# A change to a kernel

A Trainium2 kernel in raw Bass. Each change is traced through the code before it is run; then its result is given, and at the end why.

## The inputs

From the reference program:

~~~python
D_MODEL = 2048
BATCH = 1
SEQ = 256
DEPTH = 2
CHUNK = 64
N_MIXERS = 3
NORM_EPS = 1e-6
NEG = -1e30
D_FF = -(-8 * D_MODEL // (3 * 256)) * 256
CONV_WIDTH = 31
MLA_HEADS = D_MODEL // 128
Q_LORA_RANK = 512
KV_LORA_RANK = 512
QK_NOPE_DIM = 128
QK_ROPE_DIM = 64
V_HEAD_DIM = 128
MLA_ROPE_THETA = 10000.0
Q_BLOCK = 128
SWA_HEAD_DIM = 64
SWA_HEADS = D_MODEL // SWA_HEAD_DIM
SWA_KV_HEADS = SWA_HEADS // 8
WINDOW = 128
WINDOW_CHUNKS = WINDOW // CHUNK
SWA_ROPE_THETA = 150000.0
N_CONV_LAYERS = len(range(0, DEPTH, N_MIXERS))
N_MLA_LAYERS = len(range(1, DEPTH, N_MIXERS))
N_SWA_LAYERS = len(range(2, DEPTH, N_MIXERS))
kernel_name = 'hybrid_chunk_causal_conv_mla_swa_encoder'
~~~

The reference program's inputs, by name, type and shape:

~~~text
x: float32 [1, 256, 2048]
positions: int32 [1, 256]
attn_norm_g: float32 [2, 2048]
ffn_norm_g: float32 [2, 2048]
final_norm_g: float32 [2048]
conv_w_pw1: float32 [1, 2048, 4096]
conv_b_pw1: float32 [1, 4096]
conv_w_dw: float32 [1, 31, 2048]
conv_b_dw: float32 [1, 2048]
conv_ln_g: float32 [1, 2048]
conv_ln_b: float32 [1, 2048]
conv_w_pw2: float32 [1, 2048, 2048]
conv_b_pw2: float32 [1, 2048]
mla_w_dq: float32 [1, 2048, 512]
mla_q_norm_g: float32 [1, 512]
mla_w_uq: float32 [1, 512, 3072]
mla_w_dkv: float32 [1, 2048, 576]
mla_kv_norm_g: float32 [1, 512]
mla_w_ukv: float32 [1, 512, 4096]
mla_w_o: float32 [1, 2048, 2048]
swa_w_qkv: float32 [0, 2048, 2560]
swa_b_qkv: float32 [0, 2560]
swa_sinks: float32 [0, 32]
swa_w_o: float32 [0, 2048, 2048]
swa_b_o: float32 [0, 2048]
ffn_w_gate: float32 [2, 2048, 5632]
ffn_w_up: float32 [2, 2048, 5632]
ffn_w_down: float32 [2, 5632, 2048]
~~~

## The kernel

This version passes the check below. Parts that the changes do not touch are left out, as marked.

~~~python
from contextlib import ExitStack
import numpy as np
import concourse.bass as bass
from concourse import mybir
from concourse.alu_op_type import AluOpType as ALU
F32 = mybir.dt.float32
F32R = mybir.dt.float32r
I32 = mybir.dt.int32
ACT = mybir.ActivationFunctionType
AX = mybir.AxisListType
P = 128
D = 2048
S = 256
TT = S // P
KT = D // P
DFF = 5632
CH = 512
GK = 4
KG = KT // GK
RING = 4
LANDED = 64
EPS = 1e-6
TAPS = 31
HALO = TAPS - 1
# ... lines 25 to 34 stand in the diff
VD = 128
LORA = 512
LT = LORA // P
QH = NOPE + ROPE
KVH = NOPE + VD
# ... lines 40 to 43 left out
G_PW1 = 0
G_PW2 = G_PW1 + 2 * CC * KG
G_FFN0 = G_PW2 + CC * KG
G_DQ = G_FFN0 + 3 * FC * KG
G_DKV = G_DQ + KG
G_KR = G_DKV + KG
# ... lines 50 to 56 stand in the diff
TWO_PI = 2 * PI_DIGITS / 10 ** 59
TURN_BITS = 12
TURN_PIECES = 5
def turn_pieces():
    q = 10 ** 59 * 2 ** (TURN_BITS * TURN_PIECES) // (2 * PI_DIGITS)
    out = []
    for j in range(TURN_PIECES):
        shift = TURN_BITS * (TURN_PIECES - 1 - j)
        out.append(float(((q >> shift) & (2 ** TURN_BITS - 1)) * 2.0 ** (shift - TURN_BITS * TURN_PIECES)))
    return out
def encoder(nc, x, positions, attn_norm_g, ffn_norm_g, final_norm_g, conv_w_pw1, conv_b_pw1, conv_w_dw,
# ... lines 68 to 70 left out
    with ctx:
        def sb(name, shape, dt=F32):
            return ctx.enter_context(nc.sbuf_tensor(name, shape, dt))
        def sem(name):
            return ctx.enter_context(nc.semaphore(name))
# ... lines 76 to 89 stand in the diff
        vec_col = sb("vec_col", [P, R_ALL])
        bias1_col = sb("bias1_col", [P, 2 * KT])
        rlat = sb("rlat", [P, 2])
        rcomb = sb("rcomb", [P, 2])
        ssq = sb("ssq", [P, TT, CC])
        cosT = sb("cosT", [P, S])
        sinT = sb("sinT", [P, S])
        freq = sb("freq", [P, 1])
# ... lines 98 to 100 left out
        bn = sb("bn", [P, TT, HALVES, 6])
# ... lines 102 to 106 left out
        ps = ctx.enter_context(nc.psum_tensor("ps", [P, 8, 512], F32))
        vec_row = scratch[0:R_ALL, 1024:1024 + P]
        bias1_row = scratch[0:2 * KT, 1024 + P:1024 + 2 * P]
        tap_row = scratch[0:4 * TAPS, 1024 + 2 * P:1024 + 6 * P].rearrange("p (q c) -> p q c", q=4)
        ang, a_top, a_low, frac, turns, whole, pos_f, pos_i = [scratch[:, S * n:S * n + S] for n in range(8)]
        vbuf = scratch[:, 0:CM * (S + HALO)].rearrange("p (m s) -> p m s", m=CM)
# ... lines 113 to 128 stand in the diff
        ff_h = scratch[:, 1024:2048].rearrange("p (t f) -> p t f", t=TT)
        qT = scratch[:, 0:512].rearrange("p (a s) -> p a s", a=2)
        kT = scratch[:, 512:1024].rearrange("p (a s) -> p a s", a=2)
        v_sb = scratch[:, 1024:1536].rearrange("p (t f) -> p t f", t=TT)
# ... lines 133 to 149 left out
        def hi32(ap):
            return ap.bitcast(F32)
        x_in = [sem(f"x_in{t}") for t in range(TT)]
        warm = sem("warm")
        small_in = sem("small_in")
        bias2_in = sem("bias2_in")
# ... lines 156 to 162 stand in the diff
        vec_t = sem("vec_t")
        vec_done = sem("vec_done")
        chain = sem("chain")
        turn_ready = sem("turn_ready")
        rope_ready = sem("rope_ready")
        sq_act = sem("sq_act")
        rstd_ready = sem("rstd_ready")
# ... lines 170 to 175 stand in the diff
        glu_done = sem("glu_done")
        conv_step = sem("conv_step")
        diag_done = sem("diag_done")
        row_done = sem("row_done")
        conv_tr = sem("conv_tr")
        z_done = sem("z_done")
        z_sig_done = sem("z_sig_done")
        z_act_done = sem("z_act_done")
        out_added = sem("out_added")
# ... lines 185 to 193 left out
        pos_in = sem("pos_in")
# ... lines 195 to 209 left out
        rows_act = sem("rows_act")
        rows_dve = sem("rows_dve")
        stored = sem("stored")
# ... lines 213 to 224 stand in the diff
            return [(vec_row[R_ATTN:R_ATTN + 32, :], attn_norm_g.rearrange("l (t p) -> (l t) p", p=P)),
                    (vec_row[R_FFN:R_FFN + 32, :], ffn_norm_g.rearrange("l (t p) -> (l t) p", p=P)),
                    (vec_row[R_LNG:R_LNG + KT, :], rows(conv_ln_g[0])), (vec_row[R_LNB:R_LNB + KT, :], rows(conv_ln_b[0])),
# ... lines 228 to 230 left out
                    (freq[:, :], inv_freq)]
        block = ctx.enter_context(nc.Block())
        @block.sync
# ... lines 234 to 240 stand in the diff
            def tile_rows(w, rows, cols):
                return w.rearrange("(k p) n -> p k n", p=P)[:, rows, cols]
            x_t = x[0].rearrange("(t p) d -> p t d", p=P)
            small = small_inputs()
# ... lines 245 to 274 stand in the diff
                def up(g, c, i=None, per=0):
                    base = 0 if i is None else i * CH
                    for n, w in ((0, wg), (1, wu)):
# ... lines 278 to 280 left out
                def down(g, c, i=None, per=0):
                    base = 0 if i is None else i * CH
# ... lines 283 to 316 left out
            for t in range(TT):
                sp.wait_ge(rows_dve, t + 1)
                sp.dma_start(out_t[:, t, D // 2:], ytmp[:, t, D // 2:]).then_inc(stored, 16)
            sp.wait_ge(stored, 16 * 2 * TT)
        @block.gpsimd
        def _(pool):
            pool.memset(ident[:, :], 0.0).then_inc(consts, 1)
# ... lines 324 to 348 stand in the diff
            swap2 = swap.rearrange("p (h r) -> p h r", h=2)
            pool.tensor_scalar(swap2[:, :, 0:half], eye[:, :, half:ROPE], -1.0, None, ALU.mult).then_inc(swaps, 1)
            pool.tensor_copy(swap2[:, :, half:ROPE], eye[:, :, 0:half]).then_inc(swaps, 1)
            pool.wait_ge(swaps, 2)
            for n in range(2):
                pool.tensor_copy(twice[:, ROPE * n:ROPE * n + ROPE], ident[0:ROPE, 0:ROPE]).then_inc(swaps, 1)
# ... lines 355 to 360 left out
            for idx, (n, t) in enumerate(FINAL):
                pool.wait_ge(out_added, ADDED[5] + TT * CC * (FC - 1) + idx + 1)
                pool.tensor_tensor(ytmp[:, t, CH * n:CH * n + CH], resid[:, t, CH * n:CH * n + CH],
                                   row_bc[:, CH * n:CH * n + CH], ALU.mult).then_inc(scaled_g, 1)
        @block.scalar
        def _(act):
            small = small_inputs()
            for n in range(len(small) // 2, len(small)):
                act.dma_start(*small[n]).then_inc(small_in, 16)
            act.wait_ge(consts, 2)
            act.activation(esum[:, 0:1], ident[:, 0:1], ACT.Square).then_inc(warm, 1)
            act.wait_ge(warm, 1)
# ... lines 373 to 379 stand in the diff
                act.wait_ge(x_in[0], 16)
                act.activation(ytmp[:, 0, :], resid[:, 0, :], ACT.Square, accum_out=stat[:, 0:1]).then_inc(sq_act, 1)
# ... lines 382 to 397 stand in the diff
                    if kk % 2 == 0:
                        act.wait_ge(x_tr, XT[norm] + k // 2 + 1)
                    act.activation(x_hi[:, k, :], ps[:, TBANK[norm][n] + kk // 2, S * (kk % 2):S * (kk % 2) + S],
                                   ACT.Copy, scale=vec_col[:, gain + k:gain + k + 1]).then_inc(xhi_done, 1)
            def norm(norm, gain, done=0):
                for n in range(done, CC):
                    chunk_hi(norm, n, gain)
# ... lines 405 to 469 stand in the diff
            def square(g0):
                for j in range(3):
                    hi(g0 + 4 + j)
                with act.Fori(0, CC - 1) as i:
                    for j in range(KG):
                        hi(g0 + 7 + j, i, KG)
            act.wait_ge(xlo_done, norm_counts(1) + KT)
            act.dma_start(pos_i.bitcast(I32), positions[0:1, :].to_broadcast([P, S])).then_inc(pos_in, 16)
            square(G_PW2)
            def ffn(l, g0):
                hi(g0 + 3)
                def gate_sig(used, i=None):
                    for t in range(TT):
                        act.wait_ge(group_used, val(used, i, 12))
                        act.activation(ff_sig[:, t, :], ps[:, t, :], ACT.Sigmoid,
                                       scale=rstd[:, t:t + 1]).then_inc(ff_sig_done, 1)
# ... lines 486 to 582 left out
            for idx, (n, t) in enumerate(FINAL):
# ... lines 584 to 587 left out
                if (n, t) in TILE_END:
                    act.wait_ge(scaled_g, idx + 1)
                    act.wait_ge(rstd_ready, RSTD[6] + t)
                    act.activation(ytmp[:, t, 0:D // 2], ytmp[:, t, 0:D // 2], ACT.Copy,
                                   scale=rstd[:, t:t + 1]).then_inc(rows_act, 1)
                    act.wait_ge(rows_act, t + 1)
                    act.dma_start(out_t[:, t, 0:D // 2], ytmp[:, t, 0:D // 2]).then_inc(stored, 16)
        @block.vector
        def _(dve):
            links = [0]
            def link(ins):
                links[0] += 1
                ins.then_inc(chain, 1)
                dve.wait_ge(chain, links[0])
            def lo(g, i=None, per=0):
                dve.wait_ge(hi_done, val(g + 1, i, per))
                dve.tensor_tensor(w_lo[:, g % RING, :], raw[:, g % RING, :], hi32(w_hi[:, g % RING, :]),
                                  ALU.subtract).then_inc(lo_dve, 1)
            def inv_sqrt(root=rstd, c=slice(0, TT)):
                link(dve.tensor_scalar(newton[:, c].bitcast(I32), stat[:, c].bitcast(I32), 1, None, ALU.logical_shift_right))
                link(dve.tensor_scalar(root[:, c].bitcast(I32), newton[:, c].bitcast(I32), -1.0, float(0x5F3759DF),
                                       ALU.mult, ALU.add))
                for step in range(3):
                    link(dve.scalar_tensor_tensor(newton[:, c], root[:, c], -0.5, root[:, c], ALU.mult, ALU.mult))
                    link(dve.tensor_tensor(newton[:, c], newton[:, c], stat[:, c], ALU.mult))
                    last = dve.scalar_tensor_tensor(root[:, c], newton[:, c], 1.5, root[:, c], ALU.add, ALU.mult)
# ... lines 614 to 619 left out
            def chunk_lo(norm, n, gain):
                for kk in range(GK):
                    k = GK * n + kk
                    if kk % 2 == 0:
                        dve.wait_ge(xhi_done, norm_counts(norm) + k + 2)
                    dve.scalar_tensor_tensor(x_lo[:, k, :], ps[:, TBANK[norm][n] + kk // 2, S * (kk % 2):S * (kk % 2) + S],
                                             vec_col[:, gain + k:gain + k + 1], hi32(x_hi[:, k, :]),
                                             ALU.mult, ALU.subtract).then_inc(xlo_done, 1)
# ... lines 628 to 632 left out
            def first_norm(gain):
                link(dve.tensor_tensor_reduce(out=ytmp[:, 1, 0:D // 2], in0=resid[:, 1, 0:D // 2], in1=resid[:, 1, 0:D // 2],
                                              scale=1.0, scalar=0.0, op0=ALU.mult, op1=ALU.add, accum_out=stat[:, 1:2]))
# ... lines 636 to 640 left out
                for n in range(CC):
                    dve.tensor_scalar(ytmp[:, 1, CH * n:CH * n + CH], resid[:, 1, CH * n:CH * n + CH], rstd[:, 1:2],
                                      None, ALU.mult).then_inc(y_dve, 1)
                dve.wait_ge(vec_t, 1)
                dve.tensor_copy(vec_col[:, :], ps[:, 6, 0:R_ALL]).then_inc(vec_done, 1)
# ... lines 646 to 653 stand in the diff
                dve.wait_ge(out_added, ADDED[norm])
                square_sum(norm)
# ... lines 656 to 658 left out
            dve.wait_ge(y_act, CC)
            dve.wait_ge(y_dve, CC)
# ... lines 661 to 710 stand in the diff
            link(dve.tensor_scalar(stat[:, :], mv[:, :, 1], EPS, None, ALU.add))
            link(inv_sqrt())
            dve.scalar_tensor_tensor(shift[:, :], mv[:, :, 0], -1.0, rstd[:, :], ALU.mult, ALU.mult).then_inc(rstd_ready, 1)
# ... lines 714 to 738 stand in the diff
                        if i is None:
                            cols, src = slice(0, CH), ps[:, t, :]
                        else:
# ... lines 742 to 776 stand in the diff
                    cols = slice(CH * n, CH * n + CH)
                    dve.tensor_tensor(resid[:, t, cols], resid[:, t, cols], ps[:, 4 + (2 * n + t) % 4, :],
                                      ALU.add).then_inc(out_added, 1)
                    if (n, t) in TILE_END:
# ... lines 781 to 783 left out
                        inv_sqrt(c=slice(t, t + 1)).then_inc(rstd_ready, 1)
                        dve.wait_ge(rstd_ready, RSTD[6] + t)
                        dve.wait_ge(scaled_g, idx + 1)
                        dve.tensor_scalar(ytmp[:, t, D // 2:], ytmp[:, t, D // 2:], rstd[:, t:t + 1], None,
                                          ALU.mult).then_inc(rows_dve, 1)
# ... lines 789 to 953 left out
        def _(pe):
            def w_rows(tensor, slot, cols=CH):
                return tensor[:, slot, 0:(GK * CH // cols) * cols].rearrange("p (k n) -> p k n", n=cols)
            def product(dst, pairs, first, last, skip=False):
                for n, (lhsT, rhs) in enumerate(pairs):
                    ins = pe.matmul(dst, lhsT, rhs, start=first and n == 0, stop=last and n == len(pairs) - 1,
                                    skip_group_check=skip)
                return ins
# ... lines 962 to 988 left out
            def residual_transposes(norm, n, added):
                pe.wait_ge(out_added, added + TT * (n + 1))
                for b in range(2):
                    for kk in range(2):
                        for t in range(TT):
                            k = GK * n + 2 * b + kk
                            ins = pe.transpose(ps[:, TBANK[norm][n] + b, S * kk + P * t:S * kk + P * t + P],
                                               resid[:, t, P * k:P * k + P], ident[:, :])
                    ins.then_inc(x_tr, 1)
            pe.wait_ge(small_in, 16 * 10)
            pe.wait_ge(consts, 2)
            pe.transpose(ps[:, 6, 0:R_ALL], vec_row, ident[0:R_ALL, 0:R_ALL])
            pe.transpose(ps[:, 6, P:P + 2 * KT], bias1_row, ident[0:2 * KT, 0:2 * KT])
            for q in range(4):
                ins = pe.transpose(ps[:, 7, 4 * TAPS * q:4 * TAPS * q + 4 * TAPS], tap_row[:, q, :],
# ... lines 1004 to 1062 stand in the diff
                for j in range(KG):
                    if between is not None and j == KG - 1:
                        between()
                    token_group(g0 + j, None, 0, j, [ps[:, t, :] for t in range(TT)], x_hi, x_lo, GK * j, KG,
                                x_count=x_count)
                with pe.Fori(0, CC - 1) as i:
                    dst = [ps[:, bass.ds(i * TT + TT + t, 1), :].rearrange("p b n -> p (b n)") for t in range(TT)]
                    for j in range(KG):
                        token_group(g0 + KG + j, i, KG, j, dst, x_hi, x_lo, GK * j, KG)
# ... lines 1072 to 1251 left out
            KEYS = (slice(0, P), slice(P, 2 * P), slice(2 * P, 3 * P))
# ... lines 1253 to 1269 left out
XT = {0: 0, 1: KT // 2, 2: KT, 3: 3 * KT // 2, 5: 2 * KT}
TBANK = {0: (0, 2, 4, 6), 2: (0, 2, 4, 6), 3: (2, 0, 2, 4), 5: (0, 2, 4, 6)}
# ... lines 1272 to 1295 left out
~~~

## The check

Each version is built for the chip and then run in the instruction-level simulator with its race detector on. The run must end, and the outputs must be finite and agree with the reference within bounds. A version can fail by a data race, a semaphore race, a deadlock, NaN or inf, wrong values, a read of memory that it has not written, or a refusal by the build. The simulator fills memory that was never written with NaN and refuses most reads of bytes that still belong to an earlier tile. The race detector takes semaphore waits and drains, with what follows from them, as order. Queue order serves between TensorE's matmuls and transposes, except in the row-tile case below; on another engine it does not order a compute instruction's write after an earlier compute instruction's read, whatever the distance. It also counts as data races, when nothing orders them, two engines on one PSUM bank and 32-partition quadrant, reads included; two matmuls from different row tiles of one tiling mode into one bank and quadrant; and two Pool instructions in which different Q7 cores both read or both write the same 16 partitions, the cores being counted from each operand's start partition. A wait on an engine's compute instruction covers its earlier compute instructions. Most reads of SBUF or PSUM bytes last written under another tensor's name are refused, padding included.

## Change 1, to the kernel above

~~~diff
--- before.py
+++ after.py
@@ -25,10 +25,8 @@
 CC = D // CH
 CM = CH // P
 HALVES = 2 * CC
-PE_TAPS = 3
 PE_TAPS_LAST = 14
-DIAG_MORE = 2 * (PE_TAPS_LAST - PE_TAPS) - 2 * TT - (D // P - 2 * PE_TAPS)
-DVE_STEPS = 2 * (TAPS - PE_TAPS)
+DVE_STEPS = 2 * TAPS
 HEADS = 16
 NOPE = 128
 ROPE = 64
@@ -50,7 +48,6 @@
 G_ATT = G_KR + 1
 G_WO = G_ATT + 2 * PAIRS
 G_FFN1 = G_WO + CC * KG
-POOL_LO = G_FFN0 + 3
 R_ATTN, R_FFN, R_LNG, R_LNB, R_BDW, R_QN, R_KVN = 0, 32, 64, 80, 96, 112, 116
 R_ALL = 120
 PI_DIGITS = 314159265358979323846264338327950288419716939937510582097494
@@ -76,14 +73,18 @@
         resid = sb("resid", [P, TT, D])
         ytmp = sb("ytmp", [P, TT, D])
         x_hi = sb("x_hi", [P, KT, S], F32R)
+        with nc.sbuf_tensor("x_f", [P, KT, S], F32) as x_f:
+            pass
         x_lo = sb("x_lo", [P, KT, S], F32R)
         raw = sb("raw", [P, RING, GK * CH])
         w_hi = sb("w_hi", [P, RING, GK * CH], F32R)
+        with nc.sbuf_tensor("below_diag", [P, 2, GK * CH], F32):
+            with nc.sbuf_tensor("diag_last", [P, 2, PE_TAPS_LAST, P], F32) as diag_last:
+                pass
         w_lo = sb("w_lo", [P, RING, GK * CH], F32R)
         a_hi = sb("a_hi", [P, 2, LT, S], F32R)
         a_lo = sb("a_lo", [P, 2, LT, S], F32R)
         row_bc = sb("row_bc", [P, D])
-        diag_more = sb("diag_more", [P, DIAG_MORE, P])
         scratch = sb("scratch", [P, 3584])
         ident = sb("ident", [P, P])
         tap_col = sb("tap_col", [P, TAPS, KT])
@@ -113,16 +114,6 @@
         o = CM * (S + HALO)
         acc = scratch[:, o:o + CM * S].rearrange("p (m s) -> p m s", m=CM)
         glu_sig = scratch[:, o + CM * S:o + 2 * CM * S].rearrange("p (m s) -> p m s", m=CM)
-        taps = scratch[:, o + 2 * CM * S:o + 2 * CM * S + TAPS * CM].rearrange("p (w m) -> p w m", m=CM)
-        diag = row_bc[:, 0:4 * PE_TAPS * P].rearrange("p (u w c) -> p u w c", u=4, c=P)
-        slots = [diag_more[:, w, :] for w in range(DIAG_MORE)] + \
-                [ytmp[:, t, D - P * n:D - P * n + P] for t in range(TT) for n in (1, 2)] + \
-                [row_bc[:, P * w:P * w + P] for w in range(2 * PE_TAPS, D // P)]
-        early = [slots[n * (PE_TAPS_LAST - PE_TAPS):(n + 1) * (PE_TAPS_LAST - PE_TAPS)] for n in range(2)]
-        late = [[diag[:, mm, w, :] for w in range(PE_TAPS)] for mm in range(2)]
-        diag_last = [early[mm] + late[mm] for mm in range(2)]
-        order_last = [(mm, w) for mm in range(2) for w in range(PE_TAPS_LAST - PE_TAPS)] + \
-                     [(mm, w) for mm in range(2) for w in range(PE_TAPS_LAST - PE_TAPS, PE_TAPS_LAST)]
         z_buf, z_sig, z_act = [scratch[:, 1024 * n:1024 * n + 1024].rearrange("p (b f) -> p b f", b=2)
                                for n in range(3)]
         ff_sig = scratch[:, 0:1024].rearrange("p (t f) -> p t f", t=TT)
@@ -156,7 +147,6 @@
         final_g_in = sem("final_g_in")
         raw_in = [sem(f"raw_in{n}") for n in range(RING)]
         hi_done = sem("hi_done")
-        lo_pool = sem("lo_pool")
         lo_dve = sem("lo_dve")
         group_used = sem("group_used")
         consts = sem("consts")
@@ -170,6 +160,8 @@
         y_act = sem("y_act")
         y_dve = sem("y_dve")
         x_tr = sem("x_tr")
+        xf_act = sem("xf_act")
+        xf_dve = sem("xf_dve")
         xhi_done = sem("xhi_done")
         xlo_done = sem("xlo_done")
         glu_sig_done = sem("glu_sig_done")
@@ -213,12 +205,9 @@
         def val(n0, i=None, per=0):
             return n0 if i is None else i * per + n0
         def wait_lo(eng, g, i=None, per=0):
-            if g < POOL_LO:
-                eng.wait_ge(lo_pool, val(g + 1, i, per))
-            else:
-                eng.wait_ge(lo_dve, val(g - POOL_LO + 1, i, per))
+            eng.wait_ge(lo_dve, val(g - G_PW2 + 1, i, per))
         def norm_counts(n):
-            return KT * n
+            return KT * (n - 1)
         def small_inputs():
             def rows(v):
                 return v.rearrange("(t p) -> t p", p=P)
@@ -234,7 +223,9 @@
         def _(sp):
             def load(src, g, i=None, per=0, cols=CH, tiles=GK):
                 slot = g % RING
-                if g >= RING:
+                if g < G_PW2 + RING:
+                    sp.wait_ge(group_used, g - RING + 1)
+                else:
                     wait_lo(sp, g - RING, i, per)
                 sp.dma_start(raw[:, slot, 0:tiles * cols].rearrange("p (k n) -> p k n", k=tiles),
                              src).then_inc(raw_in[slot], LANDED)
@@ -245,30 +236,28 @@
             for t in range(TT):
                 sp.dma_start(resid[:, t, :], x_t[:, t, :]).then_inc(x_in[t], 16)
             w1 = conv_w_pw1[0].rearrange("(k p) (h n) -> p k h n", p=P, h=2)
-            def pw1_loads(c, i=None):
-                base = 0 if i is None else i * CH
-                for u in range(2):
+            def pw1_loads(s):
+                for j in range(KG):
+                    g = G_PW1 + KG * s + j
+                    slot = g % RING
+                    if g >= RING:
+                        sp.wait_ge(group_used, g - RING + 1)
+                    dst = raw[:, slot, :].rearrange("p (k h n) -> p k h n", k=GK, h=2)
+                    for h in range(2):
+                        if s == 0 and j == 1 and h == 0:
+                            for n in range(len(small) // 2):
+                                sp.dma_start(*small[n]).then_inc(small_in, 16)
+                            sp.wait_ge(small_in, 16 * 10)
+                        sp.dma_start(dst[:, :, h, :], w1[:, GK * j:GK * j + GK, h, CH // 2 * s:CH // 2 * (s + 1)]
+                                     ).then_inc(raw_in[slot], LANDED // 2)
+            for s in range(HALVES):
+                pw1_loads(s)
+            def square_loads(w, g0):
+                for j in range(KG):
+                    load(tile_rows(w, slice(GK * j, GK * j + GK), slice(0, CH)), g0 + j)
+                with sp.Fori(0, CC - 1) as i:
                     for j in range(KG):
-                        g = G_PW1 + 2 * KG * c + KG * u + j
-                        slot = g % RING
-                        if g >= RING:
-                            wait_lo(sp, g - RING, i, 2 * KG)
-                        dst = raw[:, slot, :].rearrange("p (k h n) -> p k h n", k=GK, h=2)
-                        for h in range(2):
-                            if i is None and c == 0 and u == 0 and j == 1 and h == 0:
-                                for n in range(len(small) // 2):
-                                    sp.dma_start(*small[n]).then_inc(small_in, 16)
-                                sp.wait_ge(small_in, 16 * 10)
-                            sp.dma_start(dst[:, :, h, :],
-                                         w1[:, GK * j:GK * j + GK, h, bass.ds(base + CH * c + CH // 2 * u, CH // 2)]
-                                         ).then_inc(raw_in[slot], LANDED // 2)
-            pw1_loads(0)
-            with sp.Fori(0, CC - 1) as i:
-                pw1_loads(1, i)
-            def square_loads(w, g0):
-                with sp.Fori(0, CC) as i:
-                    for j in range(KG):
-                        load(tile_rows(w, slice(GK * j, GK * j + GK), bass.ds(i * CH, CH)), g0 + j, i, KG)
+                        load(tile_rows(w, slice(GK * j, GK * j + GK), bass.ds(i * CH + CH, CH)), g0 + KG + j, i, KG)
             square_loads(conv_w_pw2[0], G_PW2)
             def ffn_loads(l, g0):
                 wg, wu, wd = ffn_w_gate[l], ffn_w_up[l], ffn_w_down[l]
@@ -324,25 +313,6 @@
             pool.wait_ge(consts, 1)
             pool.affine_select(out=ident[:, :], in_=ident[:, :], compare_op=ALU.not_equal, fill=1.0, base=0,
                                pattern=[[-1, P]], channel_multiplier=1).then_inc(consts, 1)
-            def lo(g, i=None, per=0):
-                pool.wait_ge(hi_done, val(g + 1, i, per))
-                pool.tensor_tensor(w_lo[:, g % RING, :], raw[:, g % RING, :], hi32(w_hi[:, g % RING, :]),
-                                   ALU.subtract).then_inc(lo_pool, 1)
-            for g in range(RING):
-                lo(g)
-            with pool.Fori(0, G_PW2 // RING) as i:
-                for g in range(RING):
-                    lo(RING + g, i, RING)
-            for b in range(KT // 2):
-                pool.wait_ge(xhi_done, norm_counts(1) + 2 * b + 2)
-                pool.tensor_tensor(x_lo[:, 2 * b:2 * b + 2, :].rearrange("p k s -> p (k s)"), z_act[:, b % 2, :],
-                                   hi32(x_hi[:, 2 * b:2 * b + 2, :]).rearrange("p k s -> p (k s)"),
-                                   ALU.subtract).then_inc(xlo_done, 2)
-            with pool.Fori(0, CC - 1) as i:
-                for g in range(RING):
-                    lo(G_PW2 + RING + g, i, RING)
-            for g in range(G_FFN0, POOL_LO):
-                lo(g)
             pool.wait_ge(rstd_ready, RSTD[3])
             half = ROPE // 2
             eye = ident[:, :].rearrange("p (h r) -> p h r", h=2)
@@ -373,7 +343,7 @@
             def hi(g, i=None, per=0):
                 slot = g % RING
                 act.wait_ge(raw_in[slot], val(LANDED * (g // RING + 1), i, LANDED * per // RING))
-                if g >= RING:
+                if g >= G_PW2 + RING:
                     act.wait_ge(group_used, val(g - RING + 1, i, per))
                 act.activation(w_hi[:, slot, :], raw[:, slot, :], ACT.Copy).then_inc(hi_done, 1)
             def first_norm(gain):
@@ -382,16 +352,16 @@
                 act.wait_ge(x_in[1], 16)
                 act.activation(ytmp[:, 1, D // 2:], resid[:, 1, D // 2:], ACT.Square, accum_out=ssq[:, 1, 0:1]).then_inc(sq_act, 1)
                 act.dma_start(row_bc[:, :], conv_b_pw2[0:1, :].to_broadcast([P, D])).then_inc(bias2_in, 16)
-                hi(0)
                 act.wait_ge(rstd_ready, 1)
                 for n in range(CC):
                     act.activation(ytmp[:, 0, CH * n:CH * n + CH], resid[:, 0, CH * n:CH * n + CH], ACT.Copy,
                                    scale=rstd[:, 0:1]).then_inc(y_act, 1)
                 act.wait_ge(vec_done, 1)
-                for n in range(CC):
-                    chunk_hi(0, n, gain)
-                    if n == 0:
-                        hi(1)
+                for b in range(0, KT // 2, 2):
+                    act.wait_ge(x_tr, b + 1)
+                    for k in (2 * b, 2 * b + 1):
+                        act.activation(x_f[:, k, :], ps[:, b, S * (k % 2):S * (k % 2) + S], ACT.Copy,
+                                       scale=vec_col[:, gain + k:gain + k + 1]).then_inc(xf_act, 1)
             def chunk_hi(norm, n, gain):
                 for kk in range(GK):
                     k = GK * n + kk
@@ -405,65 +375,55 @@
                 act.wait_ge(out_added, ADDED[norm])
                 act.activation(ytmp[:, 0, :], resid[:, 0, :], ACT.Square, accum_out=stat[:, 0:1]).then_inc(sq_act, 1)
             first_norm(R_ATTN)
-            hi(2)
-            hi(3)
             act.wait_ge(vec_done, 3)
-            def diagonals(s, i=None):
+            for mm in range(2):
+                for w in range(PE_TAPS_LAST):
+                    act.activation(diag_last[:, mm, w, :], ident[:, :], ACT.Copy,
+                                   scale=tap_col[:, w, KT - 2 + mm:KT - 1 + mm]).then_inc(diag_done, 1)
+            def gate_sigmoid(s):
+                u = s % 2
+                act.wait_ge(group_used, G_PW1 + KG * s + KG)
+                if s >= 2:
+                    act.wait_ge(glu_done, 2 * (s - 1))
                 for mm in range(2):
-                    for w in range(PE_TAPS):
-                        col = bass.ds((0 if i is None else i * CM) + 2 * s + mm, 1)
-                        act.activation(diag[:, 2 * (s % 2) + mm, w, :], ident[:, :], ACT.Copy,
-                                       scale=tap_col[:, w, col]).then_inc(diag_done, 1)
-            def diagonals_last(which):
-                for mm, w in which:
-                    act.activation(diag_last[mm][w], ident[:, :], ACT.Copy,
-                                   scale=tap_col[:, w, KT - 2 + mm:KT - 1 + mm]).then_inc(diag_done, 1)
-            def rows_out(s, i=None):
-                base = 0 if i is None else i * CH
+                    col = KT + 2 * s + mm
+                    act.activation(glu_sig[:, 2 * u + mm, :], ps[:, 2 * u + 1, S * mm:S * mm + S], ACT.Sigmoid,
+                                   bias=bias1_col[:, col:col + 1]).then_inc(glu_sig_done, 1)
+            def rows_out(s):
                 for t in range(TT):
-                    act.wait_ge(conv_tr, val(TT * s + t + 1, i, 2 * TT))
-                    act.activation(ytmp[:, t, bass.ds(base + CH // 2 * s, CH // 2)], ps[:, 4 + 2 * (s % 2) + t, 0:CH // 2],
+                    act.wait_ge(conv_tr, TT * s + t + 1)
+                    act.activation(ytmp[:, t, CH // 2 * s:CH // 2 * (s + 1)], ps[:, 4 + 2 * (s % 2) + t, 0:CH // 2],
                                    ACT.Copy).then_inc(row_done, 1)
-            def conv_half(s, i=None):
-                u = s % 2
-                if s >= HALVES - 2:
-                    n = PE_TAPS_LAST - PE_TAPS
-                    diagonals_last(order_last[n * u:n * u + n])
-                for j in range(KG):
-                    hi(G_PW1 + KG * s + 4 + j, i, 2 * KG)
-                act.wait_ge(group_used, val(G_PW1 + KG * s + KG, i, 2 * KG))
-                if s >= 2:
-                    act.wait_ge(glu_done, val((CM + 1) * (s // 2 - 1) + 2 * u + 3, i, CM + 1))
-                for mm in range(2):
-                    col = bass.ds((0 if i is None else i * CM) + KT + 2 * s + mm, 1)
-                    act.activation(glu_sig[:, 2 * u + mm, :], ps[:, 2 * u + 1, S * mm:S * mm + S], ACT.Sigmoid,
-                                   bias=bias1_col[:, col]).then_inc(glu_sig_done, 1)
-                if s == 0:
-                    act.wait_ge(out_added, TT)
-                if s < HALVES - 1:
-                    diagonals(s, i)
+            for s in range(HALVES - 1):
+                gate_sigmoid(s)
                 if s > 0:
-                    rows_out(s - 1, i)
-            conv_half(0)
-            conv_half(1)
-            with act.Fori(0, CC - 2) as i:
-                conv_half(2, i)
-                conv_half(3, i)
-            conv_half(HALVES - 2)
-            conv_half(HALVES - 1)
-            diagonals_last(order_last[2 * (PE_TAPS_LAST - PE_TAPS):])
+                    rows_out(s - 1)
+            hi(G_PW2)
+            hi(G_PW2 + 1)
+            gate_sigmoid(HALVES - 1)
+            rows_out(HALVES - 2)
+            hi(G_PW2 + 2)
+            hi(G_PW2 + 3)
             rows_out(HALVES - 1)
             act.wait_ge(rstd_ready, 2)
             for c in range(CC):
                 act.activation(ytmp[:, 0, CH * c:CH * c + CH], ytmp[:, 0, CH * c:CH * c + CH], ACT.Identity,
                                bias=shift[:, 0:1], scale=rstd[:, 0:1]).then_inc(y_act, 1)
-            def z_sigmoid(b):
+            def gain_and_sigmoid(b):
+                act.wait_ge(x_tr, XT[1] + b + 1)
+                if b >= 2:
+                    act.wait_ge(z_act_done, b - 1)
+                for kk in range(2):
+                    k = 2 * b + kk
+                    act.activation(z_buf[:, b % 2, S * kk:S * kk + S], ps[:, b, S * kk:S * kk + S], ACT.Identity,
+                                   bias=vec_col[:, R_LNB + k:R_LNB + k + 1],
+                                   scale=vec_col[:, R_LNG + k:R_LNG + k + 1]).then_inc(z_done, 1)
                 act.wait_ge(z_done, 2 * b + 2)
                 act.activation(z_sig[:, b % 2, :], z_buf[:, b % 2, :], ACT.Sigmoid).then_inc(z_sig_done, 1)
-            z_sigmoid(0)
+            gain_and_sigmoid(0)
             for b in range(KT // 2):
                 if b < KT // 2 - 1:
-                    z_sigmoid(b + 1)
+                    gain_and_sigmoid(b + 1)
                 act.wait_ge(z_act_done, b + 1)
                 act.activation(x_hi[:, 2 * b:2 * b + 2, :].rearrange("p k s -> p (k s)"), z_act[:, b % 2, :],
                                ACT.Copy).then_inc(xhi_done, 2)
@@ -646,8 +606,11 @@
                 dve.tensor_copy(bias1_col[:, :], ps[:, 6, P:P + 2 * KT]).then_inc(vec_done, 1)
                 dve.tensor_copy(tap_col[:, :, :].rearrange("p w t -> p (w t)"), ps[:, 7, 0:TAPS * KT]).then_inc(vec_done, 1)
                 dve.wait_ge(vec_done, 3)
-                for n in range(CC):
-                    chunk_lo(0, n, gain)
+                for b in range(1, KT // 2, 2):
+                    dve.wait_ge(x_tr, b + 1)
+                    for k in (2 * b, 2 * b + 1):
+                        dve.tensor_scalar(x_f[:, k, :], ps[:, b, S * (k % 2):S * (k % 2) + S],
+                                          vec_col[:, gain + k:gain + k + 1], None, ALU.mult).then_inc(xf_dve, 1)
             def norm(norm, gain, done=0):
                 for n in range(done, CC):
                     chunk_lo(norm, n, gain)
@@ -661,50 +624,41 @@
             for t in range(TT):
                 dve.tensor_tensor(resid[:, t, :], resid[:, t, :], row_bc[:, :], ALU.add).then_inc(out_added, 1)
             dve.memset(vbuf[:, :, 0:HALO], 0.0).then_inc(conv_step, 1)
-            def conv_chunk(c, i=None):
-                steps = 1 + 2 * DVE_STEPS * c
-                tile0 = (0 if i is None else i * CM) + CM * c
-                dve.wait_ge(conv_step, val(steps, i, 2 * DVE_STEPS))
-                dve.tensor_copy(taps, tap_col[:, :, bass.ds(tile0, CM)]).then_inc(glu_done, 1)
-                for u in range(2):
-                    s = 2 * c + u
-                    w0 = PE_TAPS if s < HALVES - 1 else PE_TAPS_LAST
-                    dve.wait_ge(group_used, val(G_PW1 + KG * s + KG, i, 2 * KG))
-                    if s >= 2:
-                        dve.wait_ge(conv_tr, val(TT * (s - 1), i, 2 * TT))
+            def conv_half(s):
+                u = s % 2
+                w0 = 0 if s < HALVES - 1 else PE_TAPS_LAST
+                dve.wait_ge(group_used, G_PW1 + KG * s + KG)
+                for mm in range(2):
+                    m, tile = 2 * u + mm, 2 * s + mm
+                    dve.wait_ge(glu_sig_done, tile + 1)
+                    dve.scalar_tensor_tensor(vbuf[:, m, HALO:], ps[:, 2 * u, S * mm:S * mm + S],
+                                             bias1_col[:, tile:tile + 1], glu_sig[:, m, :],
+                                             ALU.add, ALU.mult).then_inc(glu_done, 1)
+                if s >= 2:
+                    dve.wait_ge(conv_tr, TT * (s - 1))
+                for w in range(w0, TAPS):
+                    if s == HALVES - 2 and w == TAPS - 8:
+                        lo(G_PW2)
                     for mm in range(2):
-                        m = 2 * u + mm
-                        dve.wait_ge(glu_sig_done, val(CM * c + m + 1, i, CM))
-                        dve.scalar_tensor_tensor(vbuf[:, m, HALO:], ps[:, 2 * u, S * mm:S * mm + S],
-                                                 bias1_col[:, bass.ds(tile0 + m, 1)], glu_sig[:, m, :],
-                                                 ALU.add, ALU.mult).then_inc(glu_done, 1)
-                    for w in range(w0, TAPS):
-                        for mm in range(2):
-                            m = 2 * u + mm
-                            if w == w0:
-                                dve.wait_ge(glu_done, val((CM + 1) * c + m + 2, i, CM + 1))
-                                dve.tensor_scalar(acc[:, m, :], vbuf[:, m, w:w + S], taps[:, w, m:m + 1],
-                                                  vec_col[:, bass.ds(tile0 + R_BDW + m, 1)],
-                                                  ALU.mult, ALU.add).then_inc(conv_step, 1)
-                                continue
-                            dve.wait_ge(conv_step, val(steps + DVE_STEPS * u + 2 * (w - w0) + mm - 1, i,
-                                                       2 * DVE_STEPS))
-                            dve.scalar_tensor_tensor(acc[:, m, :], vbuf[:, m, w:w + S], taps[:, w, m:m + 1], acc[:, m, :],
-                                                     ALU.mult, ALU.add).then_inc(conv_step, 1)
-                    if s > 0:
-                        row_stats(s - 1, i)
-            def row_stats(s, i=None):
-                half0 = (0 if i is None else i * 2) + s
-                base = (0 if i is None else i * CH) + CH // 2 * s
+                        m, tile = 2 * u + mm, 2 * s + mm
+                        if w == w0:
+                            dve.wait_ge(glu_done, tile + 1)
+                            dve.tensor_scalar(acc[:, m, :], vbuf[:, m, w:w + S], tap_col[:, w, tile:tile + 1],
+                                              vec_col[:, R_BDW + tile:R_BDW + tile + 1],
+                                              ALU.mult, ALU.add).then_inc(conv_step, 1)
+                            continue
+                        dve.wait_ge(conv_step, 1 + DVE_STEPS * s + 2 * (w - w0) + mm - 1)
+                        dve.scalar_tensor_tensor(acc[:, m, :], vbuf[:, m, w:w + S], tap_col[:, w, tile:tile + 1],
+                                                 acc[:, m, :], ALU.mult, ALU.add).then_inc(conv_step, 1)
+                if s > 0:
+                    row_stats(s - 1)
+            def row_stats(s):
                 for t in range(TT):
-                    dve.wait_ge(row_done, val(TT * s + t + 1, i, 2 * TT))
-                    last = dve.bn_stats(bn[:, t, bass.ds(half0, 1), :].rearrange("p h s -> p (h s)"),
-                                        ytmp[:, t, bass.ds(base, CH // 2)])
+                    dve.wait_ge(row_done, TT * s + t + 1)
+                    last = dve.bn_stats(bn[:, t, s, :], ytmp[:, t, CH // 2 * s:CH // 2 * (s + 1)])
                 return last
-            conv_chunk(0)
-            with dve.Fori(0, CC - 2) as i:
-                conv_chunk(1, i)
-            conv_chunk(CC - 1)
+            for s in range(HALVES):
+                conv_half(s)
             link(row_stats(HALVES - 1))
             for t in range(TT):
                 link(dve.bn_aggr(mv[:, t, :], bn[:, t, :, :].rearrange("p c s -> p (c s)")))
@@ -714,25 +668,74 @@
             for c in range(CC):
                 dve.tensor_scalar(ytmp[:, 1, CH * c:CH * c + CH], ytmp[:, 1, CH * c:CH * c + CH], mv[:, 1, 0:1],
                                   rstd[:, 1:2], ALU.subtract, ALU.mult).then_inc(y_dve, 1)
-            def gain_and_bias(b):
-                dve.wait_ge(x_tr, XT[1] + b + 1)
-                if b >= 2:
-                    dve.wait_ge(z_act_done, b - 1)
-                for kk in range(2):
-                    k = 2 * b + kk
-                    dve.tensor_scalar(z_buf[:, b % 2, S * kk:S * kk + S], ps[:, b, S * kk:S * kk + S],
-                                      vec_col[:, R_LNG + k:R_LNG + k + 1], vec_col[:, R_LNB + k:R_LNB + k + 1],
-                                      ALU.mult, ALU.add).then_inc(z_done, 1)
-            gain_and_bias(0)
-            for b in range(KT // 2):
-                if b < KT // 2 - 1:
-                    gain_and_bias(b + 1)
+            def silu(b):
                 dve.wait_ge(z_sig_done, b + 1)
                 if b >= 2:
                     dve.wait_ge(xlo_done, norm_counts(1) + 2 * b - 2)
                 dve.tensor_tensor(z_act[:, b % 2, :], z_buf[:, b % 2, :], z_sig[:, b % 2, :],
                                   ALU.mult).then_inc(z_act_done, 1)
-            def square(g0, split=True):
+            silu(0)
+            for b in range(KT // 2):
+                if b < KT // 2 - 1:
+                    silu(b + 1)
+                dve.wait_ge(xhi_done, norm_counts(1) + 2 * b + 2)
+                dve.tensor_tensor(x_lo[:, 2 * b:2 * b + 2, :].rearrange("p k s -> p (k s)"), z_act[:, b % 2, :],
+                                  hi32(x_hi[:, 2 * b:2 * b + 2, :]).rearrange("p k s -> p (k s)"),
+                                  ALU.subtract).then_inc(xlo_done, 2)
+                if b % 2 == 0 and b // 2 < KG - 1:
+                    lo(G_PW2 + b // 2 + 1)
+            def rope_angle():
+                dve.wait_ge(xlo_done, norm_counts(1) + KT)
+                dve.wait_ge(pos_in, 16)
+                link(dve.tensor_copy(pos_f, pos_i.bitcast(I32)))
+                link(dve.tensor_scalar(ang, pos_f, freq[:, 0:1], None, ALU.mult))
+                link(dve.tensor_scalar(a_top.bitcast(I32), ang.bitcast(I32), -4096, None, ALU.bitwise_and))
+                link(dve.tensor_tensor(a_low, ang, a_top, ALU.subtract))
+                link(dve.memset(turns, 0.0))
+            def rope_turns(n):
+                piece = turn_pieces()[TURN_PIECES - 1 - n]
+                for part in (a_low, a_top):
+                    link(dve.tensor_scalar(whole.bitcast(I32), part, piece, None, ALU.mult))
+                    link(dve.scalar_tensor_tensor(frac, part, piece, whole.bitcast(I32), ALU.mult, ALU.subtract))
+                    link(dve.tensor_tensor(turns, turns, frac, ALU.add))
+            def rope_reduced(quarter, dst, n):
+                magic = 1.5 * 2.0 ** 23
+                link(dve.tensor_scalar(frac, turns, quarter, None, ALU.add))
+                link(dve.tensor_scalar(whole, frac, magic, magic, ALU.add, ALU.subtract))
+                link(dve.tensor_tensor(frac, frac, whole, ALU.subtract))
+                link(dve.tensor_scalar(frac, frac, TWO_PI, None, ALU.mult))
+                dve.tensor_scalar(dst[:, :], frac, 3.1415925, -3.1415925, ALU.min, ALU.max).then_inc(turn_ready, 1)
+                dve.wait_ge(turn_ready, n)
+            def add_block(g0, n):
+                for t in range(TT):
+                    dve.wait_ge(group_used, g0 + KG * n + KG)
+                    cols = slice(CH * n, CH * n + CH)
+                    dve.tensor_tensor(resid[:, t, cols], resid[:, t, cols], ps[:, TT * n + t, :],
+                                      ALU.add).then_inc(out_added, 1)
+            dve.wait_ge(out_added, TT)
+            lo(G_PW2 + 4)
+            rope_angle()
+            lo(G_PW2 + 5)
+            rope_turns(0)
+            lo(G_PW2 + 6)
+            rope_turns(1)
+            add_block(G_PW2, 0)
+            for j in range(KG):
+                lo(G_PW2 + 7 + j)
+                if j < 3:
+                    rope_turns(2 + j)
+            add_block(G_PW2, 1)
+            lo(G_PW2 + 11)
+            rope_reduced(0.25, cosT, 1)
+            lo(G_PW2 + 12)
+            rope_reduced(0.0, sinT, 2)
+            lo(G_PW2 + 13)
+            lo(G_PW2 + 14)
+            add_block(G_PW2, 2)
+            for j in range(KG):
+                lo(G_PW2 + 15 + j)
+            add_block(G_PW2, 3)
+            def square(g0):
                 def add(i=None):
                     for t in range(TT):
                         dve.wait_ge(group_used, val(g0 + KG if i is None else g0 + 2 * KG, i, KG))
@@ -742,35 +745,13 @@
                             cols = bass.ds(i * CH + CH, CH)
                             src = ps[:, bass.ds(i * TT + TT + t, 1), :].rearrange("p b n -> p (b n)")
                         dve.tensor_tensor(resid[:, t, cols], resid[:, t, cols], src, ALU.add).then_inc(out_added, 1)
-                for j in range(3 if split else 0):
+                for j in range(3):
                     lo(g0 + 4 + j)
                 add()
                 with dve.Fori(0, CC - 1) as i:
-                    for j in range(KG if split else 0):
+                    for j in range(KG):
                         lo(g0 + 7 + j, i, KG)
                     add(i)
-            dve.wait_ge(out_added, TT)
-            dve.wait_ge(xlo_done, norm_counts(1) + KT)
-            dve.wait_ge(pos_in, 16)
-            link(dve.tensor_copy(pos_f, pos_i.bitcast(I32)))
-            link(dve.tensor_scalar(ang, pos_f, freq[:, 0:1], None, ALU.mult))
-            link(dve.tensor_scalar(a_top.bitcast(I32), ang.bitcast(I32), -4096, None, ALU.bitwise_and))
-            link(dve.tensor_tensor(a_low, ang, a_top, ALU.subtract))
-            link(dve.memset(turns, 0.0))
-            for piece in reversed(turn_pieces()):
-                for part in (a_low, a_top):
-                    link(dve.tensor_scalar(whole.bitcast(I32), part, piece, None, ALU.mult))
-                    link(dve.scalar_tensor_tensor(frac, part, piece, whole.bitcast(I32), ALU.mult, ALU.subtract))
-                    link(dve.tensor_tensor(turns, turns, frac, ALU.add))
-            magic = 1.5 * 2.0 ** 23
-            for quarter, dst in ((0.25, cosT), (0.0, sinT)):
-                link(dve.tensor_scalar(frac, turns, quarter, None, ALU.add))
-                link(dve.tensor_scalar(whole, frac, magic, magic, ALU.add, ALU.subtract))
-                link(dve.tensor_tensor(frac, frac, whole, ALU.subtract))
-                link(dve.tensor_scalar(frac, frac, TWO_PI, None, ALU.mult))
-                dve.tensor_scalar(dst[:, :], frac, 3.1415925, -3.1415925, ALU.min, ALU.max).then_inc(turn_ready, 1)
-                dve.wait_ge(turn_ready, 1 if dst is cosT else 2)
-            square(G_PW2, split=False)
             def final_rows_and_norm():
                 for idx, (n, t) in enumerate(FINAL):
                     dve.wait_ge(final_block, idx + 1)
@@ -1004,59 +985,54 @@
                                    ident[0:4 * TAPS, 0:4 * TAPS])
             ins.then_inc(vec_t, 1)
             transposes(0, 0)
-            def channel_half(s, i=None):
+            def channel_half(s):
                 u = s % 2
                 for j in range(KG):
                     if j == 1 and s >= 2:
-                        conv_rows(s - 2, i)
+                        conv_rows(s - 2)
                     g = G_PW1 + KG * s + j
-                    wait_lo(pe, g, i, 2 * KG)
-                    wh, wl = w_rows(w_hi, g % RING), w_rows(w_lo, g % RING)
+                    pe.wait_ge(raw_in[g % RING], LANDED * (g // RING + 1))
+                    w = w_rows(raw, g % RING)
                     if s == 0:
-                        pe.wait_ge(xlo_done, GK * (j + 1))
-                    if s >= 1 and j == 0:
-                        if s == 1:
-                            pe.wait_ge(xlo_done, GK * KG)
-                        else:
-                            pe.wait_ge(glu_done, val((CM + 1) * (s // 2 - 1) + 2 * u + 3, i, CM + 1))
+                        pe.wait_ge(xf_act, GK // 2 * (j + 1))
+                        pe.wait_ge(xf_dve, GK // 2 * (j + 1))
+                    if s >= 2 and j == 0:
+                        pe.wait_ge(glu_done, 2 * (s - 1))
                     for kk in range(GK):
                         k = GK * j + kk
                         for m in range(CM):
-                            cols = slice(P * m, P * m + P)
                             ins = product(ps[:, 2 * u + m // 2, S * (m % 2):S * (m % 2) + S],
-                                          [(wh[:, kk, cols], x_hi[:, k, :]), (wh[:, kk, cols], x_lo[:, k, :]),
-                                           (wl[:, kk, cols], x_hi[:, k, :])],
-                                          j == 0 and kk == 0 and m % 2 == 0, j == KG - 1 and kk == GK - 1, skip=True)
+                                          [(w[:, kk, P * m:P * m + P], x_f[:, k, :])],
+                                          k == 0 and m % 2 == 0, k == KT - 1, skip=True)
                     ins.then_inc(group_used, 1)
-            def conv_rows(s, i=None):
+            def conv_rows(s):
                 u = s % 2
-                last = s == HALVES - 1
-                pe.wait_ge(glu_done, val((CM + 1) * (s // 2) + 2 * u + 3, i, CM + 1))
-                for n, (mm, w) in enumerate(order_last if last else [(mm, w) for mm in range(2) for w in range(PE_TAPS)]):
-                    made = 2 * PE_TAPS * s + n + 1 + (PE_TAPS_LAST - PE_TAPS if s == HALVES - 2 else 0)
-                    pe.wait_ge(diag_done, val(made, i, 4 * PE_TAPS))
-                    rhs = diag_last[mm][w] if last else diag[:, 2 * u + mm, w, :]
-                    for t in range(TT):
-                        product(ps[:, 4 + 2 * u + t, P * mm:P * mm + P],
-                                [(vbuf[:, 2 * u + mm, w + P * t:w + P * t + P], rhs)], n == 0, False, skip=True)
-                if last:
-                    pe.wait_ge(conv_step, 1 + DVE_STEPS * s + 2 * (TAPS - PE_TAPS_LAST))
-                else:
-                    pe.wait_ge(conv_step, val(1 + DVE_STEPS * (s + 1), i, 2 * DVE_STEPS))
+                pe.wait_ge(conv_step, 1 + DVE_STEPS * (s + 1))
                 for t in range(TT):
                     for mm in range(2):
-                        ins = product(ps[:, 4 + 2 * u + t, P * mm:P * mm + P],
-                                      [(acc[:, 2 * u + mm, P * t:P * t + P], ident[:, :])], False, True, skip=True)
+                        ins = pe.transpose(ps[:, 4 + 2 * u + t, P * mm:P * mm + P], acc[:, 2 * u + mm, P * t:P * t + P],
+                                           ident[:, :])
                     ins.then_inc(conv_tr, 1)
-            channel_half(0)
-            channel_half(1)
-            with pe.Fori(0, CC - 2) as i:
-                channel_half(2, i)
-                channel_half(3, i)
-            channel_half(HALVES - 2)
-            channel_half(HALVES - 1)
+            def conv_rows_last():
+                s = HALVES - 1
+                pe.wait_ge(diag_done, 2 * PE_TAPS_LAST)
+                for mm in range(2):
+                    pe.wait_ge(glu_done, 2 * s + mm + 1)
+                    for w in range(PE_TAPS_LAST):
+                        for t in range(TT):
+                            product(ps[:, 6 + t, P * mm:P * mm + P],
+                                    [(vbuf[:, 2 + mm, w + P * t:w + P * t + P], diag_last[:, mm, w, :])],
+                                    mm == 0 and w == 0, False, skip=True)
+                pe.wait_ge(conv_step, 1 + DVE_STEPS * s + 2 * (TAPS - PE_TAPS_LAST))
+                for t in range(TT):
+                    for mm in range(2):
+                        ins = product(ps[:, 6 + t, P * mm:P * mm + P],
+                                      [(acc[:, 2 + mm, P * t:P * t + P], ident[:, :])], False, True, skip=True)
+                    ins.then_inc(conv_tr, 1)
+            for s in range(HALVES):
+                channel_half(s)
             conv_rows(HALVES - 2)
-            conv_rows(HALVES - 1)
+            conv_rows_last()
             pe.wait_ge(row_done, TT * HALVES)
             transposes(1, CC)
             def square(g0, x_count, between=None):
~~~

### Trace

1. Hunks in order.
 - Constants: PE_TAPS, DIAG_MORE and POOL_LO go; DVE_STEPS becomes 62.
 - Buffers: `x_f` opened and closed before x_lo; `diag_last` opened over `below_diag` before w_lo; diag_more gone.
 - Views taps, diag, slots, early and late gone.
 - Semaphores: lo_pool gone; xf_act, xf_dve new.
 - wait_lo counts from G_PW2; norm_counts becomes KT*(n-1).
 - SP: load, pw1_loads and square_loads now partly wait on group_used.
 - Pool: every lo and the x_lo subtraction gone.
 - ACT: hi waits from G_PW2+RING; hi calls for pw1 gone; x_f, diag_last, gate_sigmoid, rows_out, gain_and_sigmoid.
 - DVE: x_f odd banks, conv_half, silu with x_lo, lo interleaved with rope, add_block.
 - PE: channel_half reads raw and x_f; conv_rows by transpose; conv_rows_last.

2. Space and overlay. x_f is 16*256*4 = 16384 bytes, the same as x_lo, which is allocated next, so it lies on x_lo. below_diag is 16384 bytes, so diag_last (2*14*128*4 = 14336 bytes) lies on w_lo slots 2 and 3 (8192 bytes each). Does any w_lo write reach diag_last before PE reads it? G_PW2 = 2*4*4 = 32, slot 0; slots 2 and 3 are written by lo(34) and lo(35) in the silu loop at b = 2 and 4, after xhi_done, which descends from `pe.wait_ge(row_done, TT * HALVES)` and so from conv_rows_last. Closed. x_lo is written in the same loop, after PE's last x_f read. diag_more is freed, so the total falls.

3. PSUM in the first norm. ACT reads banks 0, 2, 4, 6 and DVE banks 1, 3, 5, 7, each after `x_tr, b + 1`. For s = 0, j = 0 PE waits xf_act 2 and xf_dve 2: k = 0,1 from bank 0 and k = 2,3 from bank 1, which are all of j = 0's operands and also free banks 0 and 1 for its writes. At j = 3 both reach 8, which frees banks 2 to 7 for s = 1 and the conv rows. The operands raw and x_f are both F32 in SBUF, the output is 256 fp32 in one bank; legal. `k == 0 and m % 2 == 0` sets start once per bank, and m odd then overwrites on clear bits, as the Trainium skill states for one `first_mm` per bank with disjoint columns.

4. Raw ring for pw1. g = 0..3 load free; g = 4 waits group_used 1; g = 31 waits 28. PE waits raw_in[g%4] >= 64*(g//4+1); two DMAs of 32 make 64, and the next fill of that slot follows the PE read. For g = 32..35 SP waits group_used 29..32, and PE makes 8*4 = 32. Closed. In the Fori, g = 36+j waits lo_dve >= j+1+4i, so the raw bytes have been read by lo, and through lo by hi.

5. Conv half on DVE. For s = 0, w = 0: wait glu_done 1 follows the halo memset on the same engine, so the memset is covered. At w = 1, mm = 0 the wait is 1+0+2+0-1 = 2: memset plus the first acc write. Correct. s = 3 starts at base 187 = 1+62*3, with 62 steps per half made before it. s = 7 starts at 435 with w0 = 14 and makes 34; PE waits 1+434+34 = 469. Rewriting vbuf at s follows reads of s-2, which the conv_step waits inside s-1 cover. acc waits conv_tr 2*(s-1), so PE has read the s-2 rows.

6. Banks 4 to 7 in conv_rows. PE rewriting banks for s needs ACT's rows_out(s-2) finished. conv_step for s comes after row_stats(s-2) in DVE's conv_half(s-1), which waits row_done 2*(s-2)+2. Ordered. gate_sigmoid at s waits glu_done 2*(s-1), which frees glu_sig of s-2; PE waits the same count before rewriting banks 2u and 2u+1.

7. lo totals against the offsets. lo runs for 32 in conv_half(6); 33, 34, 35 in the silu loop; 36, 37, 38; 39 to 42; 43; 44, 45, 46; 47 to 50. That is 19 groups, through G_FFN0+2 = 50, what Pool used to cover. wait_lo's `g - G_PW2 + 1` matches lo_dve.

8. Who increments hi_done? The removed ACT lines are hi(0), hi(1), hi(2), hi(3) and conv_half's `hi(G_PW1 + KG * s + 4 + j, i, 2 * KG)`. They gave the counts up to 36 that absolute indices rely on: groups 0 to 31 gave 32, so after group g the count was g+1. In the new code the first hi is `hi(G_PW2)`, and `.then_inc(hi_done, 1)` takes the count to 1. Does the wait follow? DVE's `dve.wait_ge(hi_done, val(g + 1, i, per))` stands in the unchanged part; no hunk reaches it. lo_dve and xlo_done were rebased, in wait_lo and norm_counts, but this wait was not. lo(G_PW2) therefore waits for 33.

9. Can hi_done reach 33 anyway? DVE meets lo(32) in conv_half(6) at w = 23, before steps 23 to 30 of that half. ACT runs gate_sigmoid 0 to 6 and rows_out 0 to 5, then hi(32) and hi(33): hi_done = 2. Then gate_sigmoid(7) needs group_used 32 and glu_done 12; glu_done has 14 from halves 0 to 6, and PE's channel_half(7) needs glu_done 12 and, for conv_rows(5), conv_step 1+62*6 = 373, already made. So ACT passes it. rows_out(6) then waits conv_tr 13. PE's conv_rows(6) waits conv_step 1+62*7 = 435, while DVE has stopped at 373+46 = 419. ACT stops with hi_done at 2. Every other printed hi lies later on ACT's queue: hi(34) and hi(35) come behind rows_out(6), and square's behind the silu loop. The left-out ACT lines also sit later in the same stream, after square.

10. Is there another source? In the passing code a count of g+1 after hi(g) leaves no room for an increment of hi_done by another engine before this point; with one, the old lo waits would have passed before their own hi. Pool's remaining body starts by waiting `rstd_ready, RSTD[3]`, far later. So DVE waits on ACT, ACT on PE, PE on DVE.

11. Remaining places, briefly. gain_and_sigmoid waits z_act_done b-1 before reusing z_buf, and silu waits xlo_done 2b-2 on a base of 0, matching norm_counts(1) = 0. add_block(n) waits group_used 32+4n+4, matching PE's groups. turn_ready values 1 and 2 are in order. Nothing here acts before step 9.

12. Weighing. The overlays, the PSUM handover and the conv counts hold. The one fault met is the un-rebased hi_done wait: 33 is demanded where at most 2 can arrive, on every schedule, and a cycle of DVE, ACT and PE closes in half 6. No race or unwritten read was found ahead of it. The forecast is a run that never ends.

Verdict before the run: it deadlocks (chance of passing: 3 in 100).

### Result

The version deadlocked.

~~~text
DeadlockException: Deadlock detected!
simulate(): machine quiescent with 46 timeline(s) still parked — deadlock:
  core 0 I-2493: parked on SemWait { wait: SyncWait { sync_type: semaphore, id: 110, ant_name: Some("hi_done"), wait_mode: sem_ge_imm, wait_value: Some(33), wait_reg: None }, receive_overhead_ns: 7 }
  core 0 I-4430: parked on SemWait { wait: SyncWait { sync_type: semaphore, id: 130, ant_name: Some("conv_step"), wait_mode: sem_ge_imm, wait_value: Some(435), wait_reg: None }, receive_overhead_ns: 29 }
[cut]
~~~

## Trying a fix

Step 8 found it: I-2493 waits for hi_done at 33, the count `lo(G_PW2)` takes from `val(g + 1, i, per)`, and I-4430 is PE waiting for conv_step at 435. The repair must rebase that one wait on G_PW2. The message is cut after these two.

~~~diff
--- before.py
+++ after.py
@@ -561,5 +561,5 @@
                 dve.wait_ge(chain, links[0])
             def lo(g, i=None, per=0):
-                dve.wait_ge(hi_done, val(g + 1, i, per))
+                dve.wait_ge(hi_done, val(g - G_PW2 + 1, i, per))
                 dve.tensor_tensor(w_lo[:, g % RING, :], raw[:, g % RING, :], hi32(w_hi[:, g % RING, :]),
                                   ALU.subtract).then_inc(lo_dve, 1)
~~~

With hi starting at group 32, hi_done reaches g - G_PW2 + 1 exactly after hi(g), so lo(32) waits for 1, which ACT gives before rows_out(6), and the cycle opens. Every later lo keeps its own count, in the loops too. The risk is a left-out wait on hi_done with an absolute count, or a fault hidden behind half 6; the printed counts of lo_dve, xlo_done and group_used agree, so a pass is likely. Chance of passing: 90 in 100.

The patched version passed the check.

The pass confirms that rebasing this one wait on G_PW2 lets the run end with right values. It shows no left-out wait that the new count breaks in the simulator; the patched version was not run on a chip. The patch cures the fault: each lo again waits for its own group's hi. It gives up no overlap and no part of the change, and the printed code shows no other place to mend.

## Why change 1 failed

A wait for at least a count means one particular group only while every increment that the index assumes is still made. That follows from the code's arithmetic. Before the change, ACT's hi calls for groups 0 to 31 kept the absolute index true. The Trainium skill's page on debugging hangs lists unsatisfiable semaphore waits as a cause, so a chip would hang as well; not run.

The trace in hindsight. Step 8 decided the case and holds, and step 9 walked the three engines to the cycle; its 419 follows from the code and is not printed in the message. Step 10 had to exclude another source of hi_done by inference, since parts of the kernel are left out. The parked wait settles that doubt for this point: no such source brought the count to 33. The patched version's pass also bears out the checks of overlays, banks and conv counts in steps 2 to 7, on the simulator only.

To carry over. When a change removes increments of a counting semaphore, check every wait on it whose count includes them, including waits in helper functions that the diff does not touch.
